# Host-side repacking of the projection weights, K/V weight staging split over two pools, and a retimed start-up schedule for the first tile

A Trainium2 kernel in Tile, reviewed for correctness before it was run.

## The reference

~~~python
import jax, jax.numpy as jnp
from jax import lax
import numpy as np
D_MODEL = 1024
BATCH = 1
SEQ = 2048
DEPTH = 1
CONV_WIDTH = D_MODEL
CONV_K = 3
N_Q_HEADS = 16
N_KV_HEADS = 4
HEAD_DIM = 64
ATTN_WIDTH = N_Q_HEADS * HEAD_DIM
KV_WIDTH = N_KV_HEADS * HEAD_DIM
WINDOW = 128
BLOCK = 128
N_BRANCHES = 2
EPS = 1e-6
NEG_INF = -1e30
IN_SIZES = (CONV_WIDTH, CONV_WIDTH, CONV_WIDTH, CONV_WIDTH,
            ATTN_WIDTH, KV_WIDTH, KV_WIDTH, ATTN_WIDTH,
            N_BRANCHES * D_MODEL)
IN_COLS = sum(IN_SIZES)
SPLIT_POINTS = tuple(int(c) for c in np.cumsum(IN_SIZES)[:-1])
kernel_name = "hybrid_shortconv_swa_sink_gated_block"
def rms_norm(x, g):
    xf = x.astype(jnp.float32)
    y = xf * lax.rsqrt(jnp.mean(xf * xf, axis=-1, keepdims=True) + EPS)
    return (y * g.astype(jnp.float32)).astype(x.dtype)
def causal_depthwise_conv(u, w):
    s = u.shape[1]
    up = jnp.pad(u, ((0, 0), (CONV_K - 1, 0), (0, 0)))
    y = up[:, 0:s] * w[0]
    for k in range(1, CONV_K):
        y = y + up[:, k:k + s] * w[k]
    return y
def sliding_window_attention(q, k, v, sinks):
    b, s = q.shape[0], q.shape[1]
    nb = s // BLOCK
    g = N_Q_HEADS // N_KV_HEADS
    qb = q.reshape(b, nb, BLOCK, N_KV_HEADS, g, HEAD_DIM)
    def band(t):
        tb = t.reshape(b, nb, BLOCK, N_KV_HEADS, HEAD_DIM)
        prev = jnp.pad(tb[:, :-1], ((0, 0), (1, 0), (0, 0), (0, 0), (0, 0)))
        return jnp.concatenate([prev, tb], axis=2)
    kb, vb = band(k), band(v)
    scale = HEAD_DIM ** -0.5
    scores = jnp.einsum('bnqhgd,bnkhd->bnhgqk', qb.astype(jnp.float32),
                        kb.astype(jnp.float32)) * scale
    blk = jnp.arange(nb)[:, None, None]
    q_pos = blk * BLOCK + jnp.arange(BLOCK)[None, :, None]
    k_pos = (blk - 1) * BLOCK + jnp.arange(2 * BLOCK)[None, None, :]
    diff = q_pos - k_pos
    valid = (diff >= 0) & (diff < WINDOW) & (k_pos >= 0)
    scores = jnp.where(valid[None, :, None, None], scores, NEG_INF)
    sink = sinks.astype(jnp.float32).reshape(N_KV_HEADS, g)[None, None, :, :, None, None]
    m = jnp.maximum(jnp.max(scores, axis=-1, keepdims=True), sink)
    p = jnp.exp(scores - m)
    p = p / (jnp.sum(p, axis=-1, keepdims=True) + jnp.exp(sink - m))
    out = jnp.einsum('bnhgqk,bnkhd->bnqhgd', p.astype(v.dtype), vb)
    return out.reshape(b, s, ATTN_WIDTH)
def hybrid_layer(x, norm_g, w_in, conv_w, q_norm_g, k_norm_g, sinks,
                 w_conv_out, w_attn_out, gate_b, w_out):
    b, s, _ = x.shape
    h = rms_norm(x, norm_g)
    u = jnp.einsum('bsd,dc->bsc', h, w_in)
    v_c, b_c, c_c, z_c, q, k, v, z_a, gate_logits = jnp.split(u, SPLIT_POINTS, axis=-1)
    y_c = b_c * causal_depthwise_conv(c_c * v_c, conv_w)
    y_c = y_c * jax.nn.silu(z_c)
    y_a = jnp.einsum('bsc,cd->bsd', y_c, w_conv_out)
    q = rms_norm(q.reshape(b, s, N_Q_HEADS, HEAD_DIM), q_norm_g)
    k = rms_norm(k.reshape(b, s, N_KV_HEADS, HEAD_DIM), k_norm_g)
    v = v.reshape(b, s, N_KV_HEADS, HEAD_DIM)
    o = sliding_window_attention(q, k, v, sinks) * jax.nn.silu(z_a)
    y_b = jnp.einsum('bsc,cd->bsd', o, w_attn_out)
    gates = jax.nn.sigmoid(gate_logits + gate_b)
    g_a, g_b = jnp.split(gates, N_BRANCHES, axis=-1)
    merged = g_a * y_a + g_b * y_b
    return x + jnp.einsum('bsd,de->bse', merged, w_out)
def setup_inputs(seed: int = 0) -> dict:
    key = jax.random.key(seed)
    ks = jax.random.split(key, 12)
    f32 = jnp.float32
    x = jax.random.normal(ks[0], (BATCH, SEQ, D_MODEL), f32)
    norm_g = 1.0 + 0.05 * jax.random.normal(ks[1], (DEPTH, D_MODEL), f32)
    w_in = jax.random.normal(ks[2], (DEPTH, D_MODEL, IN_COLS), f32) * D_MODEL ** -0.5
    conv_w = jax.random.normal(ks[3], (DEPTH, CONV_K, CONV_WIDTH), f32) * CONV_K ** -0.5
    q_norm_g = 1.0 + 0.05 * jax.random.normal(ks[4], (DEPTH, HEAD_DIM), f32)
    k_norm_g = 1.0 + 0.05 * jax.random.normal(ks[5], (DEPTH, HEAD_DIM), f32)
    sinks = 0.5 * jax.random.normal(ks[6], (DEPTH, N_Q_HEADS), f32)
    w_conv_out = jax.random.normal(ks[7], (DEPTH, CONV_WIDTH, D_MODEL), f32) * CONV_WIDTH ** -0.5
    w_attn_out = jax.random.normal(ks[8], (DEPTH, ATTN_WIDTH, D_MODEL), f32) * ATTN_WIDTH ** -0.5
    gate_b = 0.02 * jax.random.normal(ks[9], (DEPTH, N_BRANCHES * D_MODEL), f32)
    w_out = jax.random.normal(ks[10], (DEPTH, D_MODEL, D_MODEL), f32) * D_MODEL ** -0.5
    return {"x": x, "norm_g": norm_g, "w_in": w_in, "conv_w": conv_w,
            "q_norm_g": q_norm_g, "k_norm_g": k_norm_g, "sinks": sinks,
            "w_conv_out": w_conv_out, "w_attn_out": w_attn_out,
            "gate_b": gate_b, "w_out": w_out}
def reference(x, norm_g, w_in, conv_w, q_norm_g, k_norm_g, sinks,
              w_conv_out, w_attn_out, gate_b, w_out):
    for l in range(DEPTH):
        x = hybrid_layer(x, norm_g[l], w_in[l], conv_w[l], q_norm_g[l], k_norm_g[l],
                         sinks[l], w_conv_out[l], w_attn_out[l], gate_b[l], w_out[l])
    return x
_drawn_inputs = setup_inputs
def setup_inputs(seed=0):
    import zlib
    import numpy as np
    out = dict(_drawn_inputs(seed))
    spreads = {}
    factors = {'q_norm_g': 8.0, 'k_norm_g': 8.0, 'sinks': 200.0, 'gate_b': 8.0}
    for name, (base, spread) in spreads.items():
        noise = np.random.default_rng([zlib.crc32(name.encode()), seed]).standard_normal(out[name].shape)
        drawn = base * np.exp(spread * noise) if base else spread * noise
        out[name] = __import__('jax').numpy.asarray(drawn.astype(out[name].dtype))
    for name, factor in factors.items():
        out[name] = (out[name] * factor).astype(out[name].dtype)
    return out
~~~

## The kernel before

This version passed the check below.

Parts that the change does not touch are left out, as marked.

~~~python
from contextlib import ExitStack
import concourse.bass as bass
import concourse.tile as tile
from concourse import mybir
from concourse.masks import make_identity
from concourse._compat import with_exitstack
F32 = mybir.dt.float32
F32R = mybir.dt.float32r
I32 = mybir.dt.int32
AF = mybir.ActivationFunctionType
ALU = mybir.AluOpType
AX = mybir.AxisListType
P = 128
D = 1024
KC = D // P
T = 1024
H = 512
HB = H // P
NB = T // P
NH = 16
NKV = 4
G = NH // NKV
HD = 64
UC = 256
KP = KC // 2
EPS = 1e-6
NEG = -1e30
RSQRT_MAGIC = 0x5F3759DF
WARM = 10
QWAIT = 3
Q_TWO = 0
WOVEN = 5
N_TAP, N_B = 3 * KC, 2 * KC
C_B, C_Q, C_K = N_TAP, N_TAP + N_B, N_TAP + N_B + 1
C_G = C_K + 1
C_S = C_G + KC
NC = C_S + NKV * 4
COL_V, COL_B, COL_C, COL_Z = 0, 1024, 2048, 3072
COL_Q, COL_K, COL_VV, COL_ZA = 4096, 5120, 5376, 5632
COL_GA, COL_GB = 6656, 7680
LH, UH = slice(0, HD), slice(HD, P)
HALVES = (LH, UH)
@with_exitstack
def block_kernel(
    ctx: ExitStack,
    tc: tile.TileContext,
    x: bass.AP,
    xt: bass.AP,
    consts_in: bass.AP,
    w_in: bass.AP,
    w_conv_out: bass.AP,
    w_attn_out: bass.AP,
    w_out: bass.AP,
    out: bass.AP,
):
    nc = tc.nc
    S = x.shape[1]
    NT = S // T
    x2, out2, xt2, w_in2 = x[0], out[0], xt, w_in[0]
    w_co, w_ao, w_o = w_conv_out[0], w_attn_out[0], w_out[0]
    consts = ctx.enter_context(tc.tile_pool(name="consts", bufs=1))
    oppool = ctx.enter_context(tc.tile_pool(name="oppool", bufs=28))
    wpool = ctx.enter_context(tc.tile_pool(name="wpool", bufs=8))
    rawpool = ctx.enter_context(tc.tile_pool(name="rawpool", bufs=4))
    big = ctx.enter_context(tc.tile_pool(name="big", bufs=19))
    upool = ctx.enter_context(tc.tile_pool(name="upool", bufs=2))
    small = ctx.enter_context(tc.tile_pool(name="small", bufs=12))
    ps_x = ctx.enter_context(tc.tile_pool(name="ps_x", bufs=2, space=bass.MemoryType.PSUM))
    ps_y = ctx.enter_context(tc.tile_pool(name="ps_y", bufs=1, space=bass.MemoryType.PSUM))
    ps_s = ctx.enter_context(tc.tile_pool(name="ps_s", bufs=1, space=bass.MemoryType.PSUM))
    ps_m = ctx.enter_context(tc.tile_pool(name="ps_m", bufs=3, space=bass.MemoryType.PSUM))
    dram = ctx.enter_context(tc.tile_pool(name="dram", bufs=1, space=bass.MemoryType.DRAM))
    def slot(shape, dt, name):
        return big.tile(shape, dt, tag="big", name=name)
    def optile(name, shape=(P, 2, H), dt=F32R):
        return oppool.tile(list(shape), dt, tag="op", name=name)
    def bank(name):
        return ps_x.tile([P, H], F32, tag="x", name=name)
    def mbank(name):
        return ps_m.tile([P, HB, P], F32, tag="m", name=name)
    ET = mybir.EngineType
    ctx.enter_context(tc.manual_schedule(
        engines={ET.PE, ET.Activation, ET.DVE, ET.Pool, ET.SP}))
    q2d = [[dram.tile([P, 2 * NB, 2, 2, HD], F32, name=f"q2d{t}_{j}") for j in range(NKV)]
           for t in range(NT)]
    kd = [dram.tile([NKV, P, 2, T], F32, name=f"kd{t}") for t in range(NT)]
    vd = dram.tile([NKV, HD, S // HD + 2, P], F32, name="vd")
    od = [dram.tile([KC, P, T], F32, name=f"od{t}") for t in range(NT)]
    ocd = [dram.tile([KC, P, T], F32, name=f"ocd{t}") for t in range(NT)]
    yd = [dram.tile([KC, P, T], F32, name=f"yd{t}") for t in range(NT)]
    md = [dram.tile([KC, P, T], F32, name=f"md{t}") for t in range(NT)]
    mt = [dram.tile([KC, P, T], F32, name=f"mt{t}") for t in range(NT)]
    gd = [[dram.tile([KC, P, T], F32, name=f"gd{t}_{i}") for i in range(2)] for t in range(NT)]
    def hs(q):
        return slice(q * H, (q + 1) * H)
    cols = consts.tile([P, NC], F32, name="cols")
# ... lines 97 to 100 left out
    seen = small.tile([P, 1], F32, tag="sx", bufs=4, name="seen")
    nc.scalar.activation(out=seen, in_=zf[:, 0:1], func=AF.Square)
    ident = consts.tile([P, P], F32, name="ident")
# ... lines 104 to 111 left out
    mask_i = consts.tile([P, HD], I32, name="mask_i")
    for h in range(2):
        nc.gpsimd.tensor_copy(mask_i[HALVES[h]], mask_f[HALVES[h], h, :])
    negc = consts.tile([P, HD], F32, name="negc")
    nc.gpsimd.memset(negc, NEG)
    sink_r = cols[:, C_S:NC].rearrange("p (j h c) -> p j h c", h=2, c=2)
    nsink_r = consts.tile([P, NKV, 2, 2], F32, name="nsink_r")
    gqk = consts.tile([P, 1], F32, name="gqk")
    hbias = consts.tile([P, 2 * KC], F32, name="hbias")
# ... lines 121 to 133 left out
    halo = consts.tile([P, KC, 2], F32, name="halo")
# ... lines 135 to 162 left out
    def rsqrt(a, n, name, src, scale, then):
        r = small.tile([P, n], F32, tag="sm", name=f"{name}_r")
        t = small.tile([P, n], F32, tag="sm", name=f"{name}_t")
        ts, stt = nc.vector.tensor_scalar, nc.vector.scalar_tensor_tensor
        steps = [
            lambda: ts(out=a, in0=src, scalar1=scale, scalar2=EPS, op0=ALU.mult, op1=ALU.add),
            lambda: ts(out=t.bitcast(I32), in0=a.bitcast(I32), scalar1=1, scalar2=None,
                       op0=ALU.logical_shift_right),
            lambda: ts(out=r.bitcast(I32), in0=t.bitcast(I32), scalar1=-1, scalar2=RSQRT_MAGIC,
# ... lines 172 to 177 left out
        return vec.chain(*steps, lambda: then(r))
    def split(hi, lo, src):
        nc.scalar.copy(hi, src)
        return vec.tensor_tensor(out=lo, in0=src, in1=hi.bitcast(F32), op=ALU.subtract)
    def add(o, a, b, eng=None):
        return (eng or vec).tensor_tensor(out=o, in0=a, in1=b, op=ALU.add)
    def sub(o, a, b, eng=None):
        return (eng or vec).tensor_tensor(out=o, in0=a, in1=b, op=ALU.subtract)
    def mul(o, a, b, eng=None):
        return (eng or vec).tensor_tensor(out=o, in0=a, in1=b, op=ALU.mult)
    plan, raws, ready, used, todo = [], {}, [], [0], []
    WRING, RAWS = 8, 4
    live, rawlive = [0], [0]
    def load_half(i=None):
        if i is None:
            i = next(k for k in range(2 * len(plan)) if k not in raws)
        n, h = divmod(i, 2)
        kind, srcs, key = plan[n]
        name = "w" + "_".join(str(i) for i in key) + f"_raw{h}"
        if kind == "R":
            raw = rawpool.tile([P, 2, H], F32, tag="raw", name=name)
            w, c0 = srcs
            for p in range(2):
                nc.sync.dma_start(raw[:, p], w[(2 * h + p) * P : (2 * h + p + 1) * P, c0 : c0 + H])
                for c in FIRST_X.get((i, p), ()):
                    xt_load(c, 0)
        elif kind == "S":
            raw = rawpool.tile([P, 2, KP, P], F32, tag="raw", name=name)
            w, c0 = srcs[h]
            w = w[:, c0 : c0 + P] if len(w.shape) == 2 else w[:, :, c0 : c0 + P]
            src = w.rearrange(
                "(j p r) c -> r p j c" if len(w.shape) == 2 else "(j p) r c -> r p j c", p=2,
                **({"r": P} if len(w.shape) == 2 else {}))
            for p in range(2):
                nc.sync.dma_start(raw[:, p], src[:, p])
        else:
            raw = rawpool.tile([P, KP, UC], F32, tag="raw", name=name)
            w, c0 = srcs
            src = w[:, c0 : c0 + UC].rearrange("(j p r) c -> r p j c", p=2, r=P)
            nc.sync.dma_start(raw, src[:, h])
        raws[i] = raw
        rawlive[0] += 1
    def ahead_loads():
        n = todo[0][0] if todo else len(ready)
        while len(raws) < min(2 * len(plan), 2 * n + 4) and rawlive[0] < RAWS:
            load_half()
    def wpair(name):
        return [wpool.tile([P, KP * UC], F32R, tag="w", name=f"{name}{i}") for i in "hl"]
    def pieces_of(n):
        kind, srcs, key = plan[n]
        name = "w" + "_".join(str(i) for i in key)
        w = {}
        def two(hi, lo, src):
            return (lambda: nc.scalar.copy(hi, src),
                    lambda: vec.tensor_tensor(
                        out=lo, in0=src, in1=hi.bitcast(F32), op=ALU.subtract))
        if kind == "R":
            def chunks(h):
                w[h] = tuple(v.rearrange("p (i c) -> p i c", i=2) for v in wpair(f"{name}_{h}"))
                return two(*w[h], raws[2 * n + h])
            return w, [(2, 1, lambda h=h: chunks(h)) for h in range(2)]
        if kind == "S":
            def pair(h, m1, m2, nm):
                hi, lo = (v.rearrange("p (i j c) -> p i j c", i=2, c=P) for v in wpair(f"{name}_{nm}"))
                for i, m in enumerate((m1, m2)):
                    w[m] = (hi[:, i], lo[:, i])
                return two(hi, lo, raws[2 * n + h])
            def single():
                hl = wpool.tile([P, 2, KP, P], F32R, tag="w", name=f"{name}_d")
                w[4] = (hl[:, 0], hl[:, 1])
                return two(hl[:, 0], hl[:, 1], raws[2 * n + 1][:, 1])
            def sums():
                ra, rb = raws[2 * n], raws[2 * n + 1]
                def f():
                    sub(ra[:, 0], ra[:, 0], rb[:, 0])
                    summed.append(vec.chain(
                        lambda: add(rb[:, 0], rb[:, 0], rb[:, 1]),
                        lambda: sub(rb[:, 1], rb[:, 1], ra[:, 0]),
                        lambda: sub(ra[:, 1], ra[:, 1], rb[:, 1])))
                return (lambda: None, f)
            summed = []
            def of_sums(*args):
# ... lines 260 to 263 left out
        def part(p):
            hi, lo = (v.rearrange("p (j c) -> p j c", c=UC) for v in wpair(f"{name}_{p}"))
            w[p] = (hi, lo)
            return two(hi, lo, raws[2 * n + p])
        return w, [(2, 1, lambda: part(0)), (2, 1, lambda: part(1))]
    def open_prep():
        n = len(ready)
        if n >= len(plan):
            return False
        w, pieces = pieces_of(n)
        ready.append(w)
        todo.extend((n, i) + p for i, p in enumerate(pieces))
        return True
    def piece():
        if not todo and (len(ready) > used[0] or not open_prep()):
            return None
        n, i, cost, last, f = todo[0]
        need = [2 * n + i] if plan[n][0] in "TR" else [2 * n, 2 * n + 1][: 1 + min(i, 1)]
        if live[0] + cost > WRING or any(k not in raws for k in need):
            return None
        todo.pop(0)
        live[0] += cost
        rawlive[0] -= last
        return f()
    def force(n, m):
        while m not in ready[n]:
            ab = piece()
            assert ab is not None, (plan[n], m, live)
            for f in ab:
                f()
    def unit(key):
        n = used[0]
        assert plan[n][2] == key, (plan[n][2], key)
        while len(ready) <= n:
            open_prep()
        used[0] += 1
        return n
    Y = ps_y.tile([P, H], F32, tag="y", name="Y")
    USES = (({1, 2}, 2), ({5, 6}, 2), ({7, 3}, 2), ({4}, 1))
    done = {}
    B_AT = {(0, 0): 1, (1, 0): 2, (0, 1): 8, (1, 1): 3}
    def product(ps, u, n, ops, start):
        force(u, n)
        hi, lo = ready[u][n]
        for j in range(KP):
            b = ops[n][j]
            for i, (w, m) in enumerate(((hi, 0), (hi, 1), (lo, 0))):
                nc.tensor.matmul(
                    ps, lhsT=w[:, j, :], rhs=b[:, m, :],
                    start=start and j == 0 and i == 0, stop=j == KP - 1 and i == 2,
                    skip_group_check=not start)
        d = done.setdefault(u, set())
        d.add(n)
        live[0] -= sum(c for m, c in USES if n in m and m <= d)
    def spare(name):
        return consts.tile([P, H], F32, tag="s5", bufs=2, name=name)
    def sunit(key, ops, fin, two=False):
        u = unit(key)
        nm = "_".join(str(i) for i in key)
        xb = bank(f"X{nm}")
        product(xb, u, 1, ops, True)
        nc.scalar.copy(Y, xb)
        yield
        if two:
            product(xb, u, 2, ops, False)
            fin(0, 0, xb)
            yield
        vb = bank(f"V{nm}")
        product(vb, u, 5, ops, True)
        s5 = spare(f"s5{nm}")
        nc.scalar.copy(s5, vb)
        yield
        product(Y, u, 6, ops, False)
        add(vb, s5, Y)
        yield
        if not two:
            product(xb, u, 2, ops, False)
            fin(0, 0, xb)
            yield
        product(Y, u, 7, ops, False)
        fin(1, 1, (Y, s5))
        yield
        product(vb, u, 3, ops, False)
        fin(0, 1, vb)
        yield
        product(Y, u, 4, ops, False)
        fin(1, 0, Y)
        yield
    def kv_by_token(banks, todos, last):
        for n, c in enumerate(todos):
            hi, lo = ready[c // 4][c // 2 % 2]
            for b, ps in banks:
                q, i = divmod(b, HB)
                x = plain_ops[B_AT[c % 2, q]][c // 2]
                for k, (m, w) in enumerate(((0, hi), (0, lo), (1, hi))):
                    nc.tensor.matmul(
                        ps, lhsT=x[:, m, i * P : (i + 1) * P], rhs=w[:, c % 2],
                        start=c == 0 and k == 0, stop=c == KC - 1 and k == 2)
            if last and c % 2:
                live[0] -= 2
            if len(banks) > 2 or n % 2:
                yield
    def into(dst, val, vector=False):
        if isinstance(val, tuple):
            add(dst, *val)
        elif vector:
            vec.tensor_copy(dst, val)
        else:
            nc.scalar.copy(dst, val)
    def plain(val, name):
        if isinstance(val, tuple):
            t = slot([P, H], F32, name)
            add(t, *val)
            return t
        return val
    def x_load(t, b, eng):
        xt = optile(f"x{t}_{b}", (P, D), F32)
        r0 = t * T + b * P
        eng.dma_start(xt, x2[r0 : r0 + P, :])
        return xt
    def x_square(xt, ss, i, junk=None):
        nc.scalar.activation(out=xt if junk is None else junk, in_=xt, func=AF.Square, accum_out=ss[:, i : i + 1])
    def x_rsqrt(t, b0, n, ss, dst):
        ms = small.tile([P, n], F32, tag="sm", name=f"ms{t}_{b0}")
        return rsqrt(ms, n, f"hr{t}_{b0}", ss, 1.0 / D, lambda r: nc.vector.tensor_copy(dst, r))
    def x_roots(t, q, rs):
        pt = mbank(f"ptr{t}_{q}")
        for b in range(HB):
            nc.tensor.transpose(pt[:, b, :], rs[:, b : b + 1].to_broadcast([P, P]), ident)
        rb = slot([P, H], F32, f"rb{t}_{q}")
        nc.scalar.copy(rb, pt.rearrange("p b q -> p (b q)"))
        return rb
    def gain(c):
        return cols[:, C_G + c : C_G + c + 1]
    def x_norm(h, c, rb):
        vec.scalar_tensor_tensor(
            out=h, in0=h, scalar=gain(c), in1=rb, op0=ALU.mult, op1=ALU.mult)
    def new_op(nm, m, j, ops):
        o = optile(f"op{nm}_{m}_{j}")
        ops.setdefault(m, {})[j] = o
        return o
    def op_split(t, m, j, src, ops):
        o = new_op(f"h{t}", m, j, ops)
        split(o[:, 0], o[:, 1], src)
    def raw_load(t, q, c, st):
        h = st["raw"][c, q] = slot([P, H], F32, f"h{t}_{q}_{c}")
        nc.gpsimd.dma_start(h, xt2[c * P : (c + 1) * P, t * T + q * H : t * T + (q + 1) * H])
    def norm_l(t, c, st):
        x_norm(st["raw"][c, 0], c, st["rb"][0])
    def third(c, st):
        raw = st["raw"]
        sub(raw[c - 1, 1], raw[c, 1], raw[c - 1, 1])
    def norm_r(t, c, st):
        x_norm(st["raw"][c, 1], c, st["rb"][1])
    def first_sum(j, st):
        raw = st["raw"]
        sub(raw[2 * j, 0], raw[2 * j, 1], raw[2 * j, 0])
    def second_sum(j, st):
        raw = st["raw"]
        sub(raw[2 * j, 0], raw[2 * j + 1, 1], raw[2 * j, 0])
    def last_sum(j, st, to=None):
        raw = st["raw"]
        o = raw[2 * j, 0] if to is None else to
        sub(o, raw[2 * j + 1, 0], raw[2 * j, 0])
        raw[2 * j, 0] = o
    def form(t, m, j, st):
        raw = st["raw"]
        src = {1: (0, 0), 2: (1, 0), 3: (1, 1), 5: (0, 0), 6: (0, 0), 7: (0, 1), 4: (0, 0)}[m]
        op_split(t, m, j, raw[2 * j + src[0], src[1]], st["ops"])
    tick = [0]
    at = {}
    def put(n, f):
        at.setdefault(max(n, tick[0] + 1), []).append(f)
    def run(gen):
        while True:
            tick[0] += 1
            if next(gen, gen) is gen:
                tick[0] -= 1
                return
            ahead_loads()
            hi, lo = piece() or (None, None)
            if hi:
                hi()
            for f in at.pop(tick[0], []):
                f()
            if lo:
                lo()
            vec.some(WOVEN)
    def turn4(src, name):
        pt = mbank(name)
        for b in range(HB):
            nc.tensor.transpose(pt[:, b, :], src[:, b * P : (b + 1) * P], ident)
        return pt
    rtok = consts.tile([P, NB], F32, name="rtok")
    class KV:
        def __init__(self):
            self.banks, self.ss, self.nats = {}, {}, {}
        def squares(self, n):
            q, i = divmod(n, 2)
            if i == 0:
                self.ss[q] = small.tile([P, 4 * HB], F32, tag="ss", bufs=3, name=f"kss0_{q}")
            sq = slot([P, H], F32, f"ksq0_{n}")
            nat = self.nats[n] = slot([P, 2, UC], F32, f"k0_{n}_n")
            for k in range(2):
                b = 2 * n + k
                rooted[q]()
                nc.scalar.activation(
                    out=nat[:, k], in_=self.banks[b][:, 0:UC], func=AF.Copy, scale=rtok[:, b : b + 1])
            nc.scalar.activation(out=sq, in_=nat.rearrange("p k c -> p (k c)"), func=AF.Square)
            put(tick[0] + 1, lambda: vec.tensor_reduce(
                out=self.ss[q][:, i * 8 : (i + 1) * 8], in_=sq.rearrange("p (h d) -> p h d", d=HD),
                axis=AX.X, op=ALU.add))
        def values(self, n):
            rooted[n // 2]()
# ... lines 478 to 489 left out
        def rms(self, q):
            ms = small.tile([P, 4 * HB], F32, tag="sm", name=f"k0_{q}_ms")
# ... lines 492 to 520 left out
    def head_rms(ss, name, then):
        ms = small.tile([P, 32], F32, tag="sm", name=f"{name}_ms")
        rsqrt(ms, 32, name, ss, 1.0 / HD, then)
    rqs = {}
    def fin_q(t, j):
        ss = small.tile([P, 32], F32, tag="ss", bufs=3, name=f"qss{t}_{j}")
        left = [4]
        def fin(i, q, val):
            nm = f"q{t}_{j}_{i}_{q}"
            qt = slot([P, H], F32, f"{nm}_t")
            into(qt, val)
            wait = QWAIT if (t, j) == (0, 0) else 0
            if wait:
                put(tick[0] + wait, lambda: parts(i, q, qt))
# ... lines 535 to 558 left out
        def by_query(r):
            rq = consts.tile([P, 2, HB, 2, 2], F32, tag="rq", bufs=4, name=f"rq{t}_{j}")
# ... lines 561 to 566 left out
    def fin_k(t):
        ss = small.tile([P, 32], F32, tag="ss", bufs=3, name=f"kss{t}")
# ... lines 569 to 614 left out
    lows = [consts.tile([P, 2, 2 * P], F32R, name=f"lows{i}") for i in range(2)]
# ... lines 616 to 650 left out
    def att_scores(t, j, b, ld):
# ... lines 652 to 655 left out
        sp = ps_s.tile([P, 2, 2, 2 * P], F32, tag="s", name=f"s{nm}")
# ... lines 657 to 674 left out
        st = small.tile([P, 6, G], F32, tag="st", name=f"st{nm}")
# ... lines 676 to 740 left out
    def fin_cv(t, k, ys):
        u = upool.tile([P, 2 * H + 2], F32, tag="u", name=f"u{t}_{k}")
# ... lines 743 to 795 left out
    def fin_z(t, j, src, nm, use):
# ... lines 797 to 802 left out
        def fin(i, q, val):
            k = 2 * j + i
            s = slot([P, H], F32, f"{nm}s{t}_{k}_{q}")
            def gate(a):
                nc.scalar.activation(out=s, in_=a, func=AF.Silu)
                put(tick[0] + 1, last)
            def last():
                o = other[i, q]
                mul(o, o, s)
# ... lines 812 to 818 left out
    def split_op(src, name):
        o = optile(name)
        split(o[:, 0], o[:, 1], src)
        return o
    def mm_t(ps, u, half, opt, q, first, last):
        cs = slice(half * P, (half + 1) * P)
        for n, k in enumerate((0, 2, 4, 1, 3, 5, 6, 7) if first else (0, 2, 4, 6, 1, 3, 5, 7)):
# ... lines 826 to 837 left out
    def quarters(order):
        return [(hf, q) for q in order for hf in range(2)]
    def branch(t, key, j, opt, fin, order):
        u = unit((key, t, j))
        for n, (hf, q) in enumerate(quarters(order)):
# ... lines 843 to 850 left out
    def ya_unit(t, j, opt, order):
        th = {}
        def get(n):
            for hf, q in quarters(order)[2 * n : 2 * n + 2]:
                k = 2 * j + hf
                th[k, q] = load(gd[t][0], k, q, f"tha{t}_{k}_{q}")
        def fin(k, q, ps):
            m = th[k, q]
            vec.scalar_tensor_tensor(
# ... lines 860 to 862 left out
    def yb_unit(t, j, opt, order):
        th, m1 = {}, {}
        def get(n):
            pair = upool.tile([P, 2 * H + 2], F32, tag="u", name=f"thb{t}_{j}_{n}")
            for i, (hf, q) in enumerate(quarters(order)[2 * n : 2 * n + 2]):
# ... lines 868 to 871 left out
                nc.sync.dma_start(m1[k, q], md[t][k, :, hs(q)])
        def fin(k, q, ps):
            m = th[k, q]
            vec.scalar_tensor_tensor(
# ... lines 876 to 879 left out
    def fin_o(n):
        xrs = {}
        def rows_of(i):
            return slice((2 * n + i) * P, (2 * n + i + 1) * P)
        def get(i, q):
            xr = xrs[i, q] = slot([P, H], F32, f"xr{n}_{i}_{q}")
            nc.sync.dma_start(xr, x2[rows_of(i), hs(q)])
# ... lines 887 to 893 left out
    def wo_side(n0, st):
        raw = st["raw"]
        def ld(c):
            for q in range(2):
                h = raw[c, q] = slot([P, H], F32, f"wo_{c}_{q}")
                nc.gpsimd.dma_start(h, w_o[c * P : (c + 1) * P, hs(q)])
        def sums(j):
            a, b = 2 * j, 2 * j + 1
            sub(raw[a, 1], raw[b, 1], raw[a, 1])
            sub(raw[a, 0], raw[b, 1], raw[a, 0])
        for j in range(KP):
            for i in range(2):
                put(n0 + 2 * j + i, lambda c=2 * j + i: ld(c))
# ... lines 907 to 916 left out
    NJ = KC // 2
    for t in range(NT):
        def s(key, *srcs):
            plan.append(("S", srcs, key))
        def at_(key, c0):
            s(key, (w_in2, c0), (w_in2, c0 + P))
        if t == 0:
            for i in range(2):
                plan.append(("R", (w_in2[i * H : (i + 1) * H], COL_K), ("kv", i)))
        else:
            at_(("k", t), COL_K)
            at_(("v", t), COL_VV)
        for j in range(NKV):
            at_(("q", t, j), COL_Q + j * UC)
        for k in range(KC):
            s(("cv", t, k), (w_in2, COL_C + k * P), (w_in2, COL_V + k * P))
            if k % 2:
                at_(("b", t, k // 2), COL_B + (k // 2) * UC)
        for key, c0 in (("ga", COL_GA), ("gb", COL_GB), ("za", COL_ZA), ("z", COL_Z)):
            for j in range(NJ):
                at_((key, t, j), c0 + j * UC)
        for key, w in (("ya", w_co), ("yb", w_ao)):
            for j in range(NJ):
                plan.append(("T", (w, j * UC), (key, t, j)))
    for n in range(S // P // 2):
        t, c0 = divmod(2 * n * P, T)
        s(("o", n), (mt[t], c0), (mt[t], c0 + P))
    state = {}
    def x_state(t):
        return state.setdefault(t, {"raw": {}, "ops": {}, "x": {}, "ss": {}})
    st = x_state(0)
    raw, ops, xs = st["raw"], st["ops"], st["x"]
    xts, plain_ops = {}, {}
    FIRST_X = {(0, 0): (1,), (0, 1): (2, 3), (1, 0): (4,), (1, 1): (5,), (2, 0): (6,), (2, 1): (7,)}
    def xt_load(c, q):
        if c not in xts:
            xts[c] = optile(f"xt{c}", (P, T), F32)
        h = raw[c, q] = xts[c][:, hs(q)]
        nc.sync.dma_start(h, xt2[c * P : (c + 1) * P, hs(q)])
    xt_load(0, 0)
    for n in range(3):
        load_half(n)
    xs[0] = x_load(0, 0, nc.sync)
    load_half(3)
    for b in range(1, HB):
        xs[b] = x_load(0, b, nc.sync)
    for c in range(KC):
        xt_load(c, 1)
    for b in range(HB, NB):
        xs[b] = x_load(0, b, nc.sync)
    for _ in range(WARM):
        nc.tensor.matmul(Y, lhsT=zero[:, :P], rhs=zero, start=True, stop=True)
    def plain_op(c, q):
        o = new_op("p", B_AT[c % 2, q], c // 2, plain_ops)
        h = raw[c, q]
        nc.scalar.activation(out=o[:, 0], in_=h, func=AF.Copy, scale=gain(c))
# ... lines 973 to 976 left out
        open_prep()
    for n in range(KC // 2):
        u, h = divmod(n, 2)
        ready[u][h] = tuple(v.rearrange("p (i c) -> p i c", i=2) for v in wpair(f"wkv{n}"))
        todo.pop(0)
        live[0] += 2
        rawlive[0] -= 1
        for p in range(2):
            plain_op(2 * n + p, 0)
            split(ready[u][h][0][:, p], ready[u][h][1][:, p], raws[n][:, p])
    used[0] = 2
    def stats(q, i0):
        if i0 == 0:
            st["ss"][q] = small.tile([P, HB], F32, tag="sx", bufs=4, name=f"ss0_{q}")
        for i in range(i0, i0 + 2):
            x_square(xs[q * HB + i], st["ss"][q], i)
    rooted = {}
    def roots(q):
        rooted[q] = x_rsqrt(0, q * HB, HB, st["ss"][q], rtok[:, q * HB : (q + 1) * HB])
    def turned(q):
        rooted[q]()
        st.setdefault("rb", {})[q] = x_roots(0, q, rtok[:, q * HB : (q + 1) * HB])
    def t4(j):
        last_sum(j, st, slot([P, H], F32, f"t4_{j}"))
    put(1, prep_cols)
    put(2, lambda: stats(0, 0))
    put(2, lambda: stats(0, 2))
    put(3, lambda: roots(0))
    put(6, lambda: turned(0))
    put(6, lambda: stats(1, 0))
    put(7, lambda: stats(1, 2))
    put(8, lambda: roots(1))
    put(11, lambda: turned(1))
    put(4, lambda: plain_op(0, 1))
    put(4, lambda: plain_op(2, 1))
    put(5, lambda: plain_op(4, 1))
    put(5, lambda: plain_op(6, 1))
    put(5, lambda: plain_op(1, 1))
    put(4, lambda: plain_op(3, 1))
    put(4, lambda: plain_op(5, 1))
    put(5, lambda: plain_op(7, 1))
    put(7, lambda: norm_l(0, 0, st))
    put(6, lambda: norm_l(0, 2, st))
    put(8, lambda: norm_l(0, 4, st))
    put(7, lambda: norm_l(0, 6, st))
    put(6, lambda: norm_l(0, 1, st))
    put(8, lambda: norm_l(0, 3, st))
    put(7, lambda: norm_l(0, 5, st))
    put(6, lambda: norm_l(0, 7, st))
    put(9, lambda: form(0, 1, 0, st))
    put(8, lambda: form(0, 1, 1, st))
    put(8, lambda: form(0, 1, 2, st))
    put(9, lambda: form(0, 1, 3, st))
    put(13, lambda: norm_r(0, 0, st))
    put(11, lambda: norm_r(0, 2, st))
    put(11, lambda: norm_r(0, 4, st))
    put(12, lambda: norm_r(0, 6, st))
    put(13, lambda: first_sum(0, st))
    put(12, lambda: first_sum(1, st))
    put(13, lambda: first_sum(2, st))
    put(12, lambda: first_sum(3, st))
    put(13, lambda: form(0, 5, 0, st))
    put(13, lambda: form(0, 5, 1, st))
    put(14, lambda: form(0, 5, 2, st))
    put(14, lambda: form(0, 5, 3, st))
    put(11, lambda: norm_r(0, 1, st))
    put(11, lambda: norm_r(0, 3, st))
    put(12, lambda: norm_r(0, 5, st))
    put(16, lambda: norm_r(0, 7, st))
    put(14, lambda: second_sum(0, st))
    put(13, lambda: second_sum(1, st))
    put(16, lambda: second_sum(2, st))
    put(17, lambda: second_sum(3, st))
    put(17, lambda: form(0, 6, 0, st))
    put(15, lambda: form(0, 6, 1, st))
    put(17, lambda: form(0, 6, 2, st))
    put(17, lambda: form(0, 6, 3, st))
    put(10, lambda: form(0, 2, 0, st))
    put(10, lambda: form(0, 2, 1, st))
    put(11, lambda: form(0, 2, 2, st))
    put(18, lambda: form(0, 2, 3, st))
    put(16, lambda: third(1, st))
    put(13, lambda: third(3, st))
    put(16, lambda: third(5, st))
    put(18, lambda: third(7, st))
    put(17, lambda: form(0, 7, 0, st))
    put(16, lambda: form(0, 7, 1, st))
    put(19, lambda: form(0, 7, 2, st))
    put(19, lambda: form(0, 7, 3, st))
    put(18, lambda: t4(0))
    put(19, lambda: t4(1))
    put(17, lambda: t4(2))
    put(18, lambda: t4(3))
    put(19, lambda: form(0, 3, 0, st))
    put(14, lambda: form(0, 3, 1, st))
    put(13, lambda: form(0, 3, 2, st))
    put(19, lambda: form(0, 3, 3, st))
    put(19, lambda: form(0, 4, 0, st))
    put(21, lambda: form(0, 4, 1, st))
    put(21, lambda: form(0, 4, 2, st))
    put(20, lambda: form(0, 4, 3, st))
    KV_AT = {"p": (9, 8, 14, 21), "v": (10, 8, 23, 40), "r": (12, 22), "b": (17, 21, 27, 28)}
    kv = KV()
    for n in range(4):
        put(KV_AT["p"][n], lambda n=n: kv.squares(n))
        put(KV_AT["v"][n], lambda n=n: kv.values(n))
    for q in range(2):
        put(KV_AT["r"][q], lambda q=q: kv.rms(q))
    def score_banks(nm):
        t = ps_s.tile([P, 2, H], F32, tag="s", name=f"kv{nm}")
        return [t[:, 0], t[:, 1]]
    kv.banks.update(enumerate(score_banks("a") + [bank(f"kv{i}") for i in range(2)]))
    run(kv_by_token([(b, kv.banks[b]) for b in range(HB)], range(KC), False))
    kv.banks.update((HB + i, mbank(f"kv{i}").rearrange("p b q -> p (b q)")) for i in range(2))
    run(kv_by_token([(b, kv.banks[b]) for b in (4, 5)], range(KC), False))
    zero_prev()
    kv.banks.update((6 + i, v) for i, v in enumerate(score_banks("b")))
    run(kv_by_token([(b, kv.banks[b]) for b in (6, 7)], range(KC), True))
    def attention(t, places):
        for r, n in enumerate(places):
            j, b = divmod(r, NB)
            got = {}
            def step(k, f, got=got):
# ... lines 1100 to 1110 left out
    def next_tile(t, n0):
        st = x_state(t)
        raw, ops, xs = st["raw"], st["ops"], st["x"]
        def ld(b):
            xs[b] = x_load(t, b, nc.gpsimd)
        def stats(b0):
            ss = st["ss"][b0] = small.tile([P, 2], F32, tag="sx", bufs=4, name=f"ss{t}_{b0}")
            junk = ps_s.tile([P, D], F32, tag="s", name=f"xsq{t}_{b0}")
            for i in range(2):
                x_square(xs[b0 + i], ss, i, junk)
        def norm(b0):
            q, i = divmod(b0, HB)
            if i == 0:
                rt[q] = small.tile([P, HB], F32, tag="sr", bufs=2, name=f"rt{t}_{q}")
            seen_[b0] = x_rsqrt(t, b0, 2, st["ss"][b0], rt[q][:, i : i + 2])
        def roots(q):
            for b0 in (q * HB, q * HB + 2):
                seen_[b0]()
# ... lines 1129 to 1158 left out
    for t in range(NT):
# ... lines 1160 to 1195 left out
        for n, (k, q) in enumerate((k, q) for q in range(2) for k in range(KC)):
# ... lines 1197 to 1200 left out
            early = n < 12
            put(n0 + (2 + 2 * n if early else 13 + n), oc_load)
            put(n0 + (5 + 2 * n if early else 17 + n), oc_form)
        rest = [ya_unit(t, j, opa, (1, 0)) for j in range(NJ)]
        rest += [yb_unit(t, j, opb, (0, 1)) for j in range(NJ)]
        rest[0][1](0)
        for n, (gen, get) in enumerate(rest):
            put(tick[0] + 1, lambda get=get: get(1))
            if n + 1 < len(rest):
                put(tick[0] + 5, lambda n=n: rest[n + 1][1](0))
            if n == NJ:
                if t + 1 < NT:
                    next_tile(t + 1, tick[0] + 1)
                else:
                    wo_side(tick[0] + 1, x_state(NT))
            run(gen)
        tick0 = tick[0]
    fins = [fin_o(n) for n in range(S // P // 2)]
    for n, (fin, get) in enumerate(fins):
        for i, iq in enumerate(((0, 0), (1, 1), (0, 1), (1, 0))):
            put(tick[0] + 1 + i, lambda iq=iq, get=get: get(*iq))
        run(sunit(("o", n), state[NT]["ops"], fin))
    assert not at, sorted(at)
def _layout(np, x, norm_g, w_in, conv_w, q_norm_g, k_norm_g, sinks, w_conv_out, w_attn_out, gate_b,
            w_out):
    def by_chunk(a):
        return a.reshape(-1, P).T
    def twice(a):
        return np.concatenate([a.reshape(HD, 1)] * 2)
    s = sinks.reshape(NKV, 1, 2, 2).transpose(3, 0, 1, 2)
    s = np.broadcast_to(s[:, None], (2, HD, NKV, 2, 2)).reshape(P, NKV * 4)
    cols = [by_chunk(conv_w), by_chunk(gate_b), twice(q_norm_g), twice(k_norm_g), by_chunk(norm_g), s]
    return {"x": x, "xt": x[0].T, "consts": np.concatenate(cols, axis=1), "w_in": w_in,
            "w_conv_out": w_conv_out, "w_attn_out": w_attn_out, "w_out": w_out}
def kernel(**inputs):
    import numpy as _np
    import concourse.bacc as _bacc
    from concourse.bass_utils import run_bass_kernel_spmd as _run
    nc = _bacc.Bacc(
        "TRN2", target_bir_lowering=False, num_devices=1, dynamic_dma_scratch_size=4096)
    arrays, args = {}, []
    for name, a in _layout(_np, **{k: _np.asarray(v) for k, v in inputs.items()}).items():
        a = _np.ascontiguousarray(a)
        arrays[f"in_{name}"] = a
        args.append(nc.dram_tensor(f"in_{name}", a.shape, mybir.dt.from_np(a.dtype), kind="ExternalInput").ap())
    args.append(nc.dram_tensor("out_0", arrays["in_x"].shape, F32, kind="ExternalOutput").ap())
# ... lines 1247 to 1251 left out
~~~

## The change

The weights are laid out on the host so that each half of a `w_in`, `w_conv_out` or `w_attn_out` unit arrives in one contiguous DMA, with the K/V columns passed as their own input. Half of the split K/V weights move into the "big" pool, so the weight ring has room to prepare the first query unit while the K/V products still run. The K/V pass becomes one generator driven by a list of places that takes its PSUM banks on first use. The norms, sums and operand splits of the first tile get new ticks, and the last sum is kept under its own name so that it may run before the sixth form.

~~~diff
--- before.py
+++ after.py
@@ -28,9 +28,12 @@
 RSQRT_MAGIC = 0x5F3759DF
 WARM = 10
 QWAIT = 3
 Q_TWO = 0
-WOVEN = 5
+WOVEN = 4
+KV_BIG, W_FROM = 2, 9
+W_LOADS = 0
+KV_ORDER = 0
 N_TAP, N_B = 3 * KC, 2 * KC
 C_B, C_Q, C_K = N_TAP, N_TAP + N_B, N_TAP + N_B + 1
 C_G = C_K + 1
 C_S = C_G + KC
@@ -46,8 +49,9 @@
     tc: tile.TileContext,
     x: bass.AP,
     xt: bass.AP,
     consts_in: bass.AP,
+    wkv: bass.AP,
     w_in: bass.AP,
     w_conv_out: bass.AP,
     w_attn_out: bass.AP,
     w_out: bass.AP,
@@ -55,10 +59,10 @@
 ):
     nc = tc.nc
     S = x.shape[1]
     NT = S // T
-    x2, out2, xt2, w_in2 = x[0], out[0], xt, w_in[0]
-    w_co, w_ao, w_o = w_conv_out[0], w_attn_out[0], w_out[0]
+    x2, out2, xt2, w_in2 = x[0], out[0], xt, w_in
+    w_co, w_ao, w_o = w_conv_out, w_attn_out, w_out[0]
     consts = ctx.enter_context(tc.tile_pool(name="consts", bufs=1))
     oppool = ctx.enter_context(tc.tile_pool(name="oppool", bufs=28))
     wpool = ctx.enter_context(tc.tile_pool(name="wpool", bufs=8))
     rawpool = ctx.enter_context(tc.tile_pool(name="rawpool", bufs=4))
@@ -195,27 +199,25 @@
         kind, srcs, key = plan[n]
         name = "w" + "_".join(str(i) for i in key) + f"_raw{h}"
         if kind == "R":
             raw = rawpool.tile([P, 2, H], F32, tag="raw", name=name)
-            w, c0 = srcs
             for p in range(2):
-                nc.sync.dma_start(raw[:, p], w[(2 * h + p) * P : (2 * h + p + 1) * P, c0 : c0 + H])
+                nc.sync.dma_start(raw[:, p], srcs[(2 * h + p) * P : (2 * h + p + 1) * P])
                 for c in FIRST_X.get((i, p), ()):
                     xt_load(c, 0)
         elif kind == "S":
             raw = rawpool.tile([P, 2, KP, P], F32, tag="raw", name=name)
             w, c0 = srcs[h]
-            w = w[:, c0 : c0 + P] if len(w.shape) == 2 else w[:, :, c0 : c0 + P]
-            src = w.rearrange(
-                "(j p r) c -> r p j c" if len(w.shape) == 2 else "(j p) r c -> r p j c", p=2,
-                **({"r": P} if len(w.shape) == 2 else {}))
-            for p in range(2):
-                nc.sync.dma_start(raw[:, p], src[:, p])
+            if key[0] == "o":
+                src = w[:, :, c0 : c0 + P].rearrange("(j p) r c -> r p j c", p=2)
+                for p in range(2):
+                    nc.sync.dma_start(raw[:, p], src[:, p])
+            else:
+                nc.sync.dma_start(raw, w[c0 // P].rearrange("r (p j c) -> r p j c", p=2, c=P))
         else:
             raw = rawpool.tile([P, KP, UC], F32, tag="raw", name=name)
             w, c0 = srcs
-            src = w[:, c0 : c0 + UC].rearrange("(j p r) c -> r p j c", p=2, r=P)
-            nc.sync.dma_start(raw, src[:, h])
+            nc.sync.dma_start(raw, w[c0 // UC, h].rearrange("r (j c) -> r j c", c=UC))
         raws[i] = raw
         rawlive[0] += 1
     def ahead_loads():
         n = todo[0][0] if todo else len(ready)
@@ -231,12 +233,9 @@
             return (lambda: nc.scalar.copy(hi, src),
                     lambda: vec.tensor_tensor(
                         out=lo, in0=src, in1=hi.bitcast(F32), op=ALU.subtract))
         if kind == "R":
-            def chunks(h):
-                w[h] = tuple(v.rearrange("p (i c) -> p i c", i=2) for v in wpair(f"{name}_{h}"))
-                return two(*w[h], raws[2 * n + h])
-            return w, [(2, 1, lambda h=h: chunks(h)) for h in range(2)]
+            return w, []
         if kind == "S":
             def pair(h, m1, m2, nm):
                 hi, lo = (v.rearrange("p (i j c) -> p i j c", i=2, c=P) for v in wpair(f"{name}_{nm}"))
                 for i, m in enumerate((m1, m2)):
@@ -277,9 +276,9 @@
     def piece():
         if not todo and (len(ready) > used[0] or not open_prep()):
             return None
         n, i, cost, last, f = todo[0]
-        need = [2 * n + i] if plan[n][0] in "TR" else [2 * n, 2 * n + 1][: 1 + min(i, 1)]
+        need = [2 * n + i] if plan[n][0] == "T" else [2 * n, 2 * n + 1][: 1 + min(i, 1)]
         if live[0] + cost > WRING or any(k not in raws for k in need):
             return None
         todo.pop(0)
         live[0] += cost
@@ -348,22 +347,24 @@
         yield
         product(Y, u, 4, ops, False)
         fin(1, 0, Y)
         yield
-    def kv_by_token(banks, todos, last):
-        for n, c in enumerate(todos):
-            hi, lo = ready[c // 4][c // 2 % 2]
-            for b, ps in banks:
-                q, i = divmod(b, HB)
-                x = plain_ops[B_AT[c % 2, q]][c // 2]
-                for k, (m, w) in enumerate(((0, hi), (0, lo), (1, hi))):
-                    nc.tensor.matmul(
-                        ps, lhsT=x[:, m, i * P : (i + 1) * P], rhs=w[:, c % 2],
-                        start=c == 0 and k == 0, stop=c == KC - 1 and k == 2)
-            if last and c % 2:
-                live[0] -= 2
-            if len(banks) > 2 or n % 2:
-                yield
+    def kv_by_token(places, banks):
+        for blocks, chunks, last in places:
+            for c in chunks:
+                hi, lo = ready[c // 4][c // 2 % 2]
+                for b in blocks:
+                    if b not in banks:
+                        banks[b] = bank_of(b)
+                    q, i = divmod(b, HB)
+                    x = plain_ops[B_AT[c % 2, q]][c // 2]
+                    for k, (m, w) in enumerate(((0, hi), (0, lo), (1, hi))):
+                        nc.tensor.matmul(
+                            banks[b], lhsT=x[:, m, i * P : (i + 1) * P], rhs=w[c % 2],
+                            start=c == 0 and k == 0, stop=c == KC - 1 and k == 2)
+                if last and c % 2 and c // 2 < KP - KV_BIG:
+                    live[0] -= 2
+            yield
     def into(dst, val, vector=False):
         if isinstance(val, tuple):
             add(dst, *val)
         elif vector:
@@ -422,15 +423,14 @@
         raw = st["raw"]
         sub(raw[2 * j, 0], raw[2 * j + 1, 1], raw[2 * j, 0])
     def last_sum(j, st, to=None):
         raw = st["raw"]
-        o = raw[2 * j, 0] if to is None else to
+        o = st.setdefault("t4", {})[j] = raw[2 * j, 0] if to is None else to
         sub(o, raw[2 * j + 1, 0], raw[2 * j, 0])
-        raw[2 * j, 0] = o
     def form(t, m, j, st):
         raw = st["raw"]
-        src = {1: (0, 0), 2: (1, 0), 3: (1, 1), 5: (0, 0), 6: (0, 0), 7: (0, 1), 4: (0, 0)}[m]
-        op_split(t, m, j, raw[2 * j + src[0], src[1]], st["ops"])
+        src = {1: (0, 0), 2: (1, 0), 3: (1, 1), 5: (0, 0), 6: (0, 0), 7: (0, 1)}.get(m)
+        op_split(t, m, j, raw[2 * j + src[0], src[1]] if src else st["t4"][j], st["ops"])
     tick = [0]
     at = {}
     def put(n, f):
         at.setdefault(max(n, tick[0] + 1), []).append(f)
@@ -440,9 +440,9 @@
             if next(gen, gen) is gen:
                 tick[0] -= 1
                 return
             ahead_loads()
-            hi, lo = piece() or (None, None)
+            hi, lo = (piece() if tick[0] >= W_FROM else None) or (None, None)
             if hi:
                 hi()
             for f in at.pop(tick[0], []):
                 f()
@@ -921,9 +921,9 @@
         def at_(key, c0):
             s(key, (w_in2, c0), (w_in2, c0 + P))
         if t == 0:
             for i in range(2):
-                plan.append(("R", (w_in2[i * H : (i + 1) * H], COL_K), ("kv", i)))
+                plan.append(("R", wkv[i * H : (i + 1) * H], ("kv", i)))
         else:
             at_(("k", t), COL_K)
             at_(("v", t), COL_VV)
         for j in range(NKV):
@@ -953,18 +953,10 @@
             xts[c] = optile(f"xt{c}", (P, T), F32)
         h = raw[c, q] = xts[c][:, hs(q)]
         nc.sync.dma_start(h, xt2[c * P : (c + 1) * P, hs(q)])
     xt_load(0, 0)
-    for n in range(3):
+    for n in range(4):
         load_half(n)
-    xs[0] = x_load(0, 0, nc.sync)
-    load_half(3)
-    for b in range(1, HB):
-        xs[b] = x_load(0, b, nc.sync)
-    for c in range(KC):
-        xt_load(c, 1)
-    for b in range(HB, NB):
-        xs[b] = x_load(0, b, nc.sync)
     for _ in range(WARM):
         nc.tensor.matmul(Y, lhsT=zero[:, :P], rhs=zero, start=True, stop=True)
     def plain_op(c, q):
         o = new_op("p", B_AT[c % 2, q], c // 2, plain_ops)
@@ -976,16 +968,33 @@
     for n in range(2):
         open_prep()
     for n in range(KC // 2):
         u, h = divmod(n, 2)
-        ready[u][h] = tuple(v.rearrange("p (i c) -> p i c", i=2) for v in wpair(f"wkv{n}"))
-        todo.pop(0)
-        live[0] += 2
+        if n < KP - KV_BIG:
+            live[0] += 2
+            w = [[v[:, p * H : (p + 1) * H] for p in range(2)] for v in wpair(f"wkv{n}")]
+        else:
+            w = [[slot([P, H], F32R, f"wkv{n}_{p}{i}") for p in range(2)] for i in "hl"]
+        ready[u][h] = w
         rawlive[0] -= 1
         for p in range(2):
             plain_op(2 * n + p, 0)
-            split(ready[u][h][0][:, p], ready[u][h][1][:, p], raws[n][:, p])
+            split(w[0][p], w[1][p], raws[n][:, p])
     used[0] = 2
+    def first_w(n):
+        if n == W_LOADS:
+            for _ in range(2):
+                load_half()
+    def rows(q):
+        for b in range(q * HB, (q + 1) * HB):
+            xs[b] = x_load(0, b, nc.sync)
+    first_w(3)
+    rows(0)
+    first_w(2)
+    for c in range(KC):
+        xt_load(c, 1)
+    first_w(1)
+    rows(1)
     def stats(q, i0):
         if i0 == 0:
             st["ss"][q] = small.tile([P, HB], F32, tag="sx", bufs=4, name=f"ss0_{q}")
         for i in range(i0, i0 + 2):
@@ -1000,99 +1009,105 @@
         last_sum(j, st, slot([P, H], F32, f"t4_{j}"))
     put(1, prep_cols)
     put(2, lambda: stats(0, 0))
     put(2, lambda: stats(0, 2))
-    put(3, lambda: roots(0))
+    put(2, lambda: roots(0))
     put(6, lambda: turned(0))
     put(6, lambda: stats(1, 0))
     put(7, lambda: stats(1, 2))
     put(8, lambda: roots(1))
     put(11, lambda: turned(1))
-    put(4, lambda: plain_op(0, 1))
-    put(4, lambda: plain_op(2, 1))
+    put(3, lambda: plain_op(0, 1))
+    put(3, lambda: plain_op(2, 1))
     put(5, lambda: plain_op(4, 1))
     put(5, lambda: plain_op(6, 1))
     put(5, lambda: plain_op(1, 1))
     put(4, lambda: plain_op(3, 1))
-    put(4, lambda: plain_op(5, 1))
+    put(5, lambda: plain_op(5, 1))
     put(5, lambda: plain_op(7, 1))
     put(7, lambda: norm_l(0, 0, st))
     put(6, lambda: norm_l(0, 2, st))
     put(8, lambda: norm_l(0, 4, st))
-    put(7, lambda: norm_l(0, 6, st))
+    put(6, lambda: norm_l(0, 6, st))
     put(6, lambda: norm_l(0, 1, st))
     put(8, lambda: norm_l(0, 3, st))
-    put(7, lambda: norm_l(0, 5, st))
+    put(8, lambda: norm_l(0, 5, st))
     put(6, lambda: norm_l(0, 7, st))
     put(9, lambda: form(0, 1, 0, st))
-    put(8, lambda: form(0, 1, 1, st))
-    put(8, lambda: form(0, 1, 2, st))
-    put(9, lambda: form(0, 1, 3, st))
-    put(13, lambda: norm_r(0, 0, st))
-    put(11, lambda: norm_r(0, 2, st))
-    put(11, lambda: norm_r(0, 4, st))
-    put(12, lambda: norm_r(0, 6, st))
-    put(13, lambda: first_sum(0, st))
+    put(6, lambda: form(0, 1, 1, st))
+    put(9, lambda: form(0, 1, 2, st))
+    put(12, lambda: form(0, 1, 3, st))
+    put(15, lambda: norm_r(0, 0, st))
+    put(12, lambda: norm_r(0, 2, st))
+    put(12, lambda: norm_r(0, 4, st))
+    put(13, lambda: norm_r(0, 6, st))
+    put(15, lambda: first_sum(0, st))
     put(12, lambda: first_sum(1, st))
-    put(13, lambda: first_sum(2, st))
-    put(12, lambda: first_sum(3, st))
-    put(13, lambda: form(0, 5, 0, st))
-    put(13, lambda: form(0, 5, 1, st))
-    put(14, lambda: form(0, 5, 2, st))
-    put(14, lambda: form(0, 5, 3, st))
-    put(11, lambda: norm_r(0, 1, st))
-    put(11, lambda: norm_r(0, 3, st))
-    put(12, lambda: norm_r(0, 5, st))
-    put(16, lambda: norm_r(0, 7, st))
-    put(14, lambda: second_sum(0, st))
-    put(13, lambda: second_sum(1, st))
+    put(15, lambda: first_sum(2, st))
+    put(14, lambda: first_sum(3, st))
+    put(16, lambda: form(0, 5, 0, st))
+    put(14, lambda: form(0, 5, 1, st))
+    put(16, lambda: form(0, 5, 2, st))
+    put(15, lambda: form(0, 5, 3, st))
+    put(14, lambda: norm_r(0, 1, st))
+    put(12, lambda: norm_r(0, 3, st))
+    put(11, lambda: norm_r(0, 5, st))
+    put(13, lambda: norm_r(0, 7, st))
+    put(16, lambda: second_sum(0, st))
+    put(14, lambda: second_sum(1, st))
     put(16, lambda: second_sum(2, st))
     put(17, lambda: second_sum(3, st))
     put(17, lambda: form(0, 6, 0, st))
-    put(15, lambda: form(0, 6, 1, st))
+    put(17, lambda: form(0, 6, 1, st))
     put(17, lambda: form(0, 6, 2, st))
     put(17, lambda: form(0, 6, 3, st))
-    put(10, lambda: form(0, 2, 0, st))
-    put(10, lambda: form(0, 2, 1, st))
-    put(11, lambda: form(0, 2, 2, st))
-    put(18, lambda: form(0, 2, 3, st))
-    put(16, lambda: third(1, st))
-    put(13, lambda: third(3, st))
+    put(13, lambda: form(0, 2, 0, st))
+    put(9, lambda: form(0, 2, 1, st))
+    put(15, lambda: form(0, 2, 2, st))
+    put(17, lambda: form(0, 2, 3, st))
+    put(18, lambda: third(1, st))
+    put(16, lambda: third(3, st))
     put(16, lambda: third(5, st))
-    put(18, lambda: third(7, st))
-    put(17, lambda: form(0, 7, 0, st))
-    put(16, lambda: form(0, 7, 1, st))
+    put(15, lambda: third(7, st))
+    put(19, lambda: form(0, 7, 0, st))
+    put(19, lambda: form(0, 7, 1, st))
     put(19, lambda: form(0, 7, 2, st))
-    put(19, lambda: form(0, 7, 3, st))
-    put(18, lambda: t4(0))
-    put(19, lambda: t4(1))
-    put(17, lambda: t4(2))
-    put(18, lambda: t4(3))
-    put(19, lambda: form(0, 3, 0, st))
-    put(14, lambda: form(0, 3, 1, st))
-    put(13, lambda: form(0, 3, 2, st))
-    put(19, lambda: form(0, 3, 3, st))
-    put(19, lambda: form(0, 4, 0, st))
+    put(16, lambda: form(0, 7, 3, st))
+    put(19, lambda: t4(0))
+    put(20, lambda: t4(1))
+    put(16, lambda: t4(2))
+    put(17, lambda: t4(3))
+    put(20, lambda: form(0, 3, 0, st))
+    put(13, lambda: form(0, 3, 1, st))
+    put(16, lambda: form(0, 3, 2, st))
+    put(21, lambda: form(0, 3, 3, st))
+    put(20, lambda: form(0, 4, 0, st))
     put(21, lambda: form(0, 4, 1, st))
     put(21, lambda: form(0, 4, 2, st))
-    put(20, lambda: form(0, 4, 3, st))
-    KV_AT = {"p": (9, 8, 14, 21), "v": (10, 8, 23, 40), "r": (12, 22), "b": (17, 21, 27, 28)}
+    put(21, lambda: form(0, 4, 3, st))
+    KV_AT = {"p": (9, 8, 13, 21), "v": (11, 8, 23, 42), "r": (11, 23), "b": (18, 19, 28, 33)}
     kv = KV()
     for n in range(4):
         put(KV_AT["p"][n], lambda n=n: kv.squares(n))
         put(KV_AT["v"][n], lambda n=n: kv.values(n))
     for q in range(2):
         put(KV_AT["r"][q], lambda q=q: kv.rms(q))
-    def score_banks(nm):
-        t = ps_s.tile([P, 2, H], F32, tag="s", name=f"kv{nm}")
-        return [t[:, 0], t[:, 1]]
-    kv.banks.update(enumerate(score_banks("a") + [bank(f"kv{i}") for i in range(2)]))
-    run(kv_by_token([(b, kv.banks[b]) for b in range(HB)], range(KC), False))
-    kv.banks.update((HB + i, mbank(f"kv{i}").rearrange("p b q -> p (b q)")) for i in range(2))
-    run(kv_by_token([(b, kv.banks[b]) for b in (4, 5)], range(KC), False))
+    halves = {}
+    def bank_of(b):
+        if b in (2, 3):
+            return bank(f"kv{b}")
+        if b in (4, 5):
+            return mbank(f"kv{b}").rearrange("p b q -> p (b q)")
+        if b % 2 == 0:
+            halves[b] = ps_s.tile([P, 2, H], F32, tag="s", name=f"kv{b}")
+        return halves[b - b % 2][:, b % 2]
+    first = [(range(HB), (c,), False) for c in range(KC)]
+    run(kv_by_token(first, kv.banks))
     zero_prev()
-    kv.banks.update((6 + i, v) for i, v in enumerate(score_banks("b")))
-    run(kv_by_token([(b, kv.banks[b]) for b in (6, 7)], range(KC), True))
+    run(kv_by_token([((4 + 2 * n, 5 + 2 * n), (2 * k, 2 * k + 1), n == 1) for n, k in (
+        ((0, 0), (0, 1), (0, 2), (0, 3), (1, 0), (1, 1), (1, 2), (1, 3)),
+        ((0, 0), (0, 1), (1, 0), (1, 1), (0, 2), (0, 3), (1, 2), (1, 3)),
+        ((0, 0), (1, 0), (0, 1), (1, 1), (0, 2), (1, 2), (0, 3), (1, 3)))[KV_ORDER]], kv.banks))
     def attention(t, places):
         for r, n in enumerate(places):
             j, b = divmod(r, NB)
             got = {}
@@ -1226,13 +1241,17 @@
     def by_chunk(a):
         return a.reshape(-1, P).T
     def twice(a):
         return np.concatenate([a.reshape(HD, 1)] * 2)
+    def branch(a):
+        return a.reshape(KP, 2, P, -1, UC).transpose(3, 1, 2, 0, 4).reshape(-1, 2, P, KP * UC)
     s = sinks.reshape(NKV, 1, 2, 2).transpose(3, 0, 1, 2)
     s = np.broadcast_to(s[:, None], (2, HD, NKV, 2, 2)).reshape(P, NKV * 4)
     cols = [by_chunk(conv_w), by_chunk(gate_b), twice(q_norm_g), twice(k_norm_g), by_chunk(norm_g), s]
-    return {"x": x, "xt": x[0].T, "consts": np.concatenate(cols, axis=1), "w_in": w_in,
-            "w_conv_out": w_conv_out, "w_attn_out": w_attn_out, "w_out": w_out}
+    return {"x": x, "xt": x[0].T, "consts": np.concatenate(cols, axis=1),
+            "wkv": w_in[0, :, COL_K:COL_ZA],
+            "w_in": w_in.reshape(KP, 2, P, -1, P).transpose(3, 2, 1, 0, 4).reshape(-1, P, KC * P),
+            "w_conv_out": branch(w_conv_out), "w_attn_out": branch(w_attn_out), "w_out": w_out}
 def kernel(**inputs):
     import numpy as _np
     import concourse.bacc as _bacc
     from concourse.bass_utils import run_bass_kernel_spmd as _run
~~~

## The check

The check is the build for the chip, then a run in the instruction-level simulator with its race detector on. The run must end, and the outputs must be finite and agree with the reference within bounds. The ways it can end:

A. it passes
B. a data race: two accesses to the same memory (SBUF, PSUM or DRAM) that nothing orders, a PSUM bank conflict among them
C. a semaphore race: a wait that different increments can meet, or an increment or clear that is not ordered with a wait and can change what the wait sees
D. deadlock or hang: instructions wait on each other for ever, whether the build finds the cycle, the simulator stops, or the run times out
E. NaN or inf turns up in an output or on the way
F. wrong values: finite, but they differ from the reference by more than the check allows
G. a read of memory that was never written or still holds another tile's data, or an access out of bounds
H. the build refuses the kernel: no space, an operand or instruction that the hardware rules do not allow, or a check of the builder such as low-precision accumulation
I. the chip stops the program with an error

## The review, before the run

**Host layout.** `w_in.reshape(KP, 2, P, -1, P).transpose(3, 2, 1, 0, 4)` gives (block, r, p, j, c). The load takes `w[c0 // P]` as `r (p j c)`, so row (2j+p)·128+r lands as before. There are 8704 = 68·128 columns and every `COL_*` is a multiple of 128. `branch` gives (block, p, r, j, c), read as `w[c0 // UC, h]`, which matches. `wkv` is columns 5120 to 5632, 512 wide. The dict order matches the new argument order. The "o" units read `mt` through the old pattern.

**K/V weights.** `ready[u][h]` is [hi pair, lo pair], and `rhs=w[c % 2]` picks chunk 2n+p. Halves 0 and 1 take 4 "w" slots; halves 2 and 3 take 8 "big" slots as F32R. A `bitcast` on a whole tile is already done in `rsqrt`.

**Weight ring.** `live` starts at 4. From tick 9 the first query unit adds 2 and 1, reaching 7. The next pair waits for tick 13, where `live[0] -= 2` follows the last matmuls on half 0. Tick 14 gives back 2 more. Only halves 0 and 1 are returned, so the count balances. "R" units now return no pieces and nothing pops `todo` for them.

**PSUM.** Ticks 1–8 fill blocks 0–3, 9–12 fill 4 and 5, and 13–16 fill 6 and 7. The single "s" slot is rewritten at tick 13; its readers `squares(0)` and `values(0)` come at 9 and 11. Blocks 4 and 5 hold two of three "m" slots until `values(2)` at 23. `turned(1)` uses the third at 11 and empties it in the same call. `start` and `stop` are right because each bank sees chunks 0 to 7 in order.

**Op pool, 28 slots.** The start holds 8 `xt`, 8 plain and 8 row tiles, 24 in all. Tick 5 peaks at 23, tick 16 at 22 and tick 17 at 26. At tick 19 it is 22 forms plus chunks 0, 1, 2, 3, 4 and 7, exactly 28. `t4(0)` and `t4(1)` then free chunks before the next forms. Tick 21 ends at 28 forms with every `xt` gone. It fits with no slack.

**Big pool, 19 slots.** With the 8 weight slots, rb, three naturals and a square, tick 13 needs about 13. Values staging adds a few at other ticks. The weight slots have had their last matmul by tick 16, before `t4(2)` runs.

**Form order.** Within a tick, callbacks run in `put` order.
- `form(0,1,1)` at 6 follows `norm_l` of chunk 2 at 6.
- `first_sum` runs at 15, 12, 15, 14, after form 1 at 9, 6, 9, 12 and after each `norm_r`.
- Form 5 is listed before `second_sum` where both share a tick (14 and 16).
- `third` at 18, 16, 16, 15 follows `first_sum`, the earlier reader of the same half.
- `t4(2)` at 16 precedes form 6 at 17. This is safe because `last_sum` no longer replaces `raw[2j, 0]`.
- Products 1, 5, 6, 2, 7, 3, 4 come at ticks 17–23; the latest forms are at 12, 16, 17, 17, 19, 21, 21.

**K/V statistics.** `squares(1)` at 8 precedes `squares(0)` at 9, which makes `ss[0]`. The reduction queued for tick 9 sits behind `squares(0)` in the list, so the tile exists. `rms` at 11 and 23 follows reductions at 9, 10, 14 and 22.

**Least trust.** The left-out consumers of `KV_AT["b"]` now run at 18 and 19 with one "m" slot free. If the first were emptied only behind the second's own copy, the slots would deadlock. `values(3)` at 42 must also precede the first attention scores in the "s" slot. `WOVEN` at 4 gives the second K chain about 20 steps before tick 28. The left-out part of `wo_side` must call `last_sum`, or `st["t4"]` is missing. The visible style (immediate evacuation, forced chains such as `rooted[q]()`) favours all four.

Chances: A 0.78, B 0.02, C 0.01, D 0.07, E 0.01, F 0.03, G 0.03, H 0.04, I 0.01.

Forecast: A

## The result

The version passed the check. It also gave the right result on a Trainium2 chip.

## Which parts matter

Each of these was run through the same check:

- the change without its part at lines 199 to 238 (from `w, c0 = srcs`) of the kernel before: was refused by the build ("ValueError: too many values to unpack (expected 2) /   line 1272, in kernel: block_kernel(tc, *args) /   line 963, in block_kernel: load_half(n)")

## Why

The run ended, its outputs agreed with the reference, and the chip agreed too. The printed lines account for most of this.

**Layout and loads.** The host order (block, r, p, j, c) of `w_in` and the load `w[c0 // P].rearrange("r (p j c) -> r p j c", p=2, c=P)` describe the same bytes. So do `branch` and `w[c0 // UC, h]`. Swapping p and j on the host side only would keep every shape legal and give wrong values (not run).

The "R" load and its plan entry also had to change together. With lines 199 to 238 put back, `w, c0 = srcs` tries to unpack the slice of `wkv` now held in the plan, and the build stops at `load_half(n)` with "too many values to unpack (expected 2)". That run shows the coupling only. It stops before any relaid weight could be computed on.

**Prep queue.** "R" units now `return w, []`, so the start-up loop no longer pops `todo`. A `todo.pop(0)` kept there would pop an empty list (not run).

**Weight ring.** `live[0] += 2` runs for halves 0 and 1 only, and `c // 2 < KP - KV_BIG` returns 2 for exactly those halves, at ticks 13 and 14. Without that condition the count would drop by 8 after rising by 4, and `piece()` would believe in ring slots that do not exist (not run).

**The fourth-product sum.** `t4(2)` moves to tick 16, ahead of `form(0, 6, 2, st)` at 17. The old line `raw[2 * j, 0] = o` would have made form 6 split the later sum. The new code writes to `st["t4"][j]`, and only form 4 reads it there. Within tick 16, form 5, `second_sum(2)` and `t4(2)` run in that order, because callbacks run in `put` order.

**In-place norms.** All `plain_op` calls for the right half run by tick 5, before any `norm_r` at 11 or later scales the same bytes. `turned(1)` is put before the `norm_r` of tick 11, so `st["rb"][1]` exists.

**Op slots.** Ticks 19 and 21 both fill the pool, tick 19 with `xt` chunks still to be read. At tick 19 there are 22 forms once `form(0, 7, 2, st)` is written, plus `xt` chunks 0, 1, 2, 3, 4 and 7, which makes 28 of 28. Chunk 5 was last read at tick 16 and chunk 6 at tick 17. One more form put at tick 19 ahead of `form(0, 7, 2, st)`, unless it is itself the last reader of a chunk, would leave `form(0, 7, 2, st)` waiting for a slot, with `t4(0)`, the next call to free a chunk, behind it. That would be a slot deadlock at build (not run).

**PSUM.** Blocks 0 and 1 are last read by `values(0)` at tick 11, and `bank_of(6)` takes the single "s" slot at 13. Blocks 2 and 3 are read at tick 8, and the "x" banks are next wanted at 17. Each K/V bank sees chunks 0 to 7 in order, so `start=c == 0 and k == 0` and `stop=c == KC - 1 and k == 2` bracket one group.

**Statistics.** `squares(1)` at tick 8 comes before `squares(0)` at 9, and only the latter makes `ss[0]`. The reduction that `squares(1)` defers to tick 9 is appended after `squares(0)`, which was put during setup. Moving `squares(0)` to tick 10 would make that reduction look up a missing key (not run).

**Not settled.** The bodies behind `KV_AT["b"]` and `values`, and the rest of `next_tile` and `wo_side`, are left out. That they fit the "m", "s" and "big" slots rests on the pass alone. No run varied a tick, `KV_BIG`, `KV_ORDER` or `WOVEN`.

## On a chip

The chip run agreed for the inputs it was given. In general a pass of the check trusts the simulator's model of the written-bits: `Y` is seeded by `nc.scalar.copy(Y, xb)` and then added to without `start`, and the Trainium skill's page "PSUM — Partial Sum Buffer" says that ScalarE writes leave those bits alone, so the sum relies on the bits set by the `WARM` matmuls. This rests on that page and the code.

## The review in hindsight

The forecast was right. Two steps stand out. The first was the op-pool count, "exactly 28" at tick 19, done with each chunk's last reader rather than by feel. The second was the remark that `t4(2)` before form 6 is safe "because `last_sum` no longer replaces `raw[2j, 0]`", which ties the new tick to the edit that permits it.

It also closed the `ss[0]` question by `put` order, which is easy to miss because `squares(1)` runs first.

One step is thin: the big pool was settled with "about 13" and "Values staging adds a few at other ticks". Only tick 13 was counted there. The pass shows that the pool fits, but the review did not prove it. The places marked as least trusted all depended on left-out lines and were weighed reasonably.

## What to carry to other kernels

When work is moved to other ticks, list for each buffer its in-place writers and its readers in issue order, and check that a result written early does not replace a name that a later reader still uses. Recount every pool tick by tick, counting a tile until its last access in the code. When a plan entry or a host layout changes shape, change its consumer in the same edit; the run with the old load code was refused at the unpacking.
